# A change to a kernel

A Trainium2 kernel in raw Bass. Each change is traced through the code before it is run; then its result is given, and at the end why.

## The inputs

From the reference program:

~~~python
D_MODEL = 1024
BATCH = 1
SEQ = 512
DEPTH = 1
DEC_BATCH = 1
DEC_SEQ = 64
PAST_LEN = 256
CHUNK = 64
HEAD_DIM = 64
A_HEADS = 8
A_KV_HEADS = 2
A_GROUP = A_HEADS // A_KV_HEADS
WINDOW = 128
WIN_CHUNKS = WINDOW // CHUNK
B_HEADS = 8
FOX_BLOCK = 128
ROPE_THETA = 10000.0
ATTN_SCALE = HEAD_DIM ** -0.5
A_Q = A_HEADS * HEAD_DIM
A_KV = A_KV_HEADS * HEAD_DIM
B_W = B_HEADS * HEAD_DIM
IN_COLS = A_Q + 2 * A_KV + 3 * B_W + B_HEADS + 2 * D_MODEL
PEER_HEADS = 8
N_SUBKEYS = 128
N_EXPERTS = N_SUBKEYS * N_SUBKEYS
PEER_TOPK = 16
PEER_KEY_DIM = 256
PEER_HALF = PEER_KEY_DIM // 2
PEER_BLOCK = 128
RMS_EPS = 1e-6
FGATE_BIAS_INIT = 3.0
kernel_name = 'hybrid_swa_fox_peer_stream_step'
_drawn_inputs = setup_inputs
def setup_inputs(seed: int = 0) -> dict:
    key = jax.random.key(seed)
    ks = jax.random.split(key, 20)
    f32 = jnp.float32
    def nrm(k, shape, scale):
        return jax.random.normal(k, shape, f32) * scale
    swa_rows = min(WINDOW, PAST_LEN)
    return {
        'x_prompt': nrm(ks[0], (BATCH, SEQ, D_MODEL), 1.0),
        'x_sample': nrm(ks[1], (DEC_BATCH, DEC_SEQ, D_MODEL), 1.0),
        'cache_swa_k': nrm(ks[2], (DEPTH, DEC_BATCH, swa_rows, A_KV_HEADS, HEAD_DIM), 1.0),
        'cache_swa_v': nrm(ks[3], (DEPTH, DEC_BATCH, swa_rows, A_KV_HEADS, HEAD_DIM), 1.0),
        'cache_fox_k': nrm(ks[4], (DEPTH, DEC_BATCH, PAST_LEN, B_HEADS, HEAD_DIM), 1.0),
        'cache_fox_v': nrm(ks[5], (DEPTH, DEC_BATCH, PAST_LEN, B_HEADS, HEAD_DIM), 1.0),
        'cache_fox_logf': jax.nn.log_sigmoid(FGATE_BIAS_INIT + nrm(ks[6], (DEPTH, DEC_BATCH, PAST_LEN, B_HEADS), 0.5)),
        'g_mix': 1.0 + nrm(ks[7], (DEPTH, D_MODEL), 0.02),
        'w_in': nrm(ks[8], (DEPTH, D_MODEL, IN_COLS), D_MODEL ** -0.5),
        'b_fgate': FGATE_BIAS_INIT + nrm(ks[9], (DEPTH, B_HEADS), 0.1),
        'sinks': nrm(ks[10], (DEPTH, A_HEADS), 0.5),
        'w_a_out': nrm(ks[11], (DEPTH, A_Q, D_MODEL), A_Q ** -0.5),
        'w_b_out': nrm(ks[12], (DEPTH, B_W, D_MODEL), B_W ** -0.5),
        'w_out': nrm(ks[13], (DEPTH, D_MODEL, D_MODEL), D_MODEL ** -0.5),
        'g_ffn': 1.0 + nrm(ks[14], (DEPTH, D_MODEL), 0.02),
        'w_pq': nrm(ks[15], (DEPTH, D_MODEL, PEER_HEADS * PEER_KEY_DIM), D_MODEL ** -0.5),
        'peer_sub_keys': nrm(ks[16], (DEPTH, PEER_HEADS, 2, N_SUBKEYS, PEER_HALF), PEER_HALF ** -0.5),
        'peer_u': nrm(ks[17], (DEPTH, N_EXPERTS, D_MODEL), D_MODEL ** -0.5),
        'peer_v': nrm(ks[18], (DEPTH, N_EXPERTS, D_MODEL), 0.2),
        'g_final': 1.0 + nrm(ks[19], (D_MODEL,), 0.02),
    }
def setup_inputs(seed=0):
    import zlib
    import numpy as np
    out = dict(_drawn_inputs(seed))
    spreads = {}
    factors = {'cache_fox_logf': 44.352, 'g_mix': 2.846, 'sinks': 64.0, 'g_ffn': 11.28, 'g_final': 7.998}
    for name, (base, spread) in spreads.items():
        noise = np.random.default_rng([zlib.crc32(name.encode()), seed]).standard_normal(out[name].shape)
        drawn = base * np.exp(spread * noise) if base else spread * noise
        out[name] = __import__('jax').numpy.asarray(drawn.astype(out[name].dtype))
    for name, factor in factors.items():
        out[name] = (out[name] * factor).astype(out[name].dtype)
    return out
~~~

## The kernel

This version passes the check below. Parts that the changes do not touch are left out, as marked.

~~~python
from contextlib import ExitStack
import numpy as np
import concourse.bass as bass
from concourse import mybir
ALU = mybir.AluOpType
ACT = mybir.ActivationFunctionType
AX_X = mybir.AxisListType.X
F32 = mybir.dt.float32
U32 = mybir.dt.uint32
P = 128
D = 1024
KC = D // P
SEQ, DEC, PAST = 512, 64, 256
HD = 64
HEADS = 8
KV = 2
GRP = HEADS // KV
WINDOW = 128
SCALE = HD ** -0.5
EPS = 1e-6
MASKED = -1e30
REPLACED = -3e38
TILES = 5
ROWS = [P, P, P, P, DEC]
PART = {"A": (0, 1), "B": (2, 3, 4)}
TOKENS = {"A": 256, "B": 320}
TOPK = 16
NSUB = 128
GROUP = TOPK
RING = 8
DIAGS = 4
GROUPS_A = 2 * HEADS
GROUPS = GROUPS_A + 2 * HEADS + HEADS // 2
UNROLLED = 24
RATE_A, RATE_B = 1.75, 1.26
ATTENTION_COST, SELECT_COST = 1.0, 0.75
PROJ = [("qa", 0), ("qa", 1), ("kv", 0), ("qb", 0), ("qb", 1), ("kb", 0), ("kb", 1), ("vb", 0), ("vb", 1)]
PC = 256
STAGED = ("qa", "kv", "qb", "kb")
VECTOR_SLOTS = (3, 7, 11, 15)
STAGES = 4
BANKS = 4
TRI = 896
C_IDENT, C_CAUSAL, C_FOLD, C_COS, C_SIN, C_IOTA, C_END = 0, 128, 256, 512, 672, 832, 848
def part_of(t):
    return "A" if t in PART["A"] else "B"
def column_of(t):
    return P * (t - PART[part_of(t)][0])
def group_place(g):
    if g < GROUPS_A:
        return g % 2, g // 2
    n = g - GROUPS_A
    return (2 + n // HEADS, n % HEADS) if n < 2 * HEADS else (4, 2 * (n - 2 * HEADS))
def slots_of_pe(g):
    return [j for j in range(GROUP) if g >= GROUPS_A or j not in VECTOR_SLOTS]
def pe_before(g):
    n = len(VECTOR_SLOTS)
    if isinstance(g, int) and g < GROUPS_A:
        return g * (GROUP - n)
    return g * GROUP - GROUPS_A * n
def branches(part):
    return [(t, br) for br in ("swa", "fox") for t in PART[part]]
def units(part):
    return [(t, br, h) for t, br in branches(part) for h in range(HEADS)]
def branch_number(t, br):
    return (branches("A") + branches("B")).index((t, br))
def unit_number(t, br, h):
    return branch_number(t, br) * HEADS + h
def attention_items(part):
    n = len(units(part))
    out = ([], [], [])
    for v in range(n + 2):
        here = out[0 if v < n // 2 else 1 if v < n // 2 + 2 else 2]
        here.append((("att", part, v), ATTENTION_COST))
        if v >= 9 and (v - 9) % 8 == 0:
            here.append((("ytr",) + branches(part)[(v - 9) // 8], 1.0))
    return out
def gate_items(part, b):
    us = TOKENS[part] * 4 / 2400
    return [(("gate", part, m, w), us * (KC if w < 2 else KC // 2)) for m in range(KC) for w in (b, b + 2)]
def output_items(part):
    out = []
    for q in range(4):
        for t in PART[part]:
            out.append((("wout", part, q, t), KC * 256 * 4 / 2400))
            if q == 3:
                out.append((("norm", 5 + t), 2.0))
    return out
def project_items(part):
    once = {4: [("norm", 2)], 8: [("norm", 3)], 11: [("norm", 4)], 14: [("forget", t) for t in range(TILES)],
            17: [("logf",)], 20: [("cumulate",)]} if part == "A" else {}
    out, waiting = [], None
    for n, (c, half) in enumerate(PROJ):
        for t in PART[part]:
            out.append((("proj", n, t), KC * PC * 4 / 2400))
            if waiting:
                out.append((("tr",) + waiting, 0.5))
                if waiting == ("kv", PART[part][-1]):
                    first = len(out)
            last = half == 1 or c == "kv"
            waiting = (c, t) if last and c in STAGED else None
    early, late = out[:first], out[first:]
    for n, items in sorted(once.items(), reverse=True):
        where = early if n < first else late
        at = n + 1 if n < first else n + 1 - first
        where[at:at] = [(i, 0.5) for i in items]
    return early, late
def interleave(a, b):
    out, n = [], 0
    for k, item in enumerate(a):
        out.append(item)
        while n < len(b) * (k + 1) // len(a):
            out.append(b[n])
            n += 1
    return out
def front_items(part):
    early, late = project_items(part)
    window, change, forget = attention_items(part)
    return (early + interleave(late, window) + change + interleave(gate_items(part, 0), forget) +
            gate_items(part, 1) + output_items(part))
def select_items(g):
    return [("score", g), ("halves", g), ("sums", g), ("places", g), ("weights", g)]
def plan():
    before = [("norm", 0), ("norm", 1)] + [i for i, _ in front_items("A")]
    before += [("query", "A", 0, 0), ("query", "A", 0, 1)]
    before += select_items(0) + select_items(1)
    rest = front_items("B")
    for h in range(HEADS):
        rest += [(("query", "B", h, p), KC * TOKENS["B"] * 4 / 2400) for p in range(2)]
        for g in (GROUPS_A + h, GROUPS_A + HEADS + h):
            rest += [(i, SELECT_COST) for i in select_items(g)]
        if h % 2 == 0:
            rest.append((("even", h // 2), 0.4))
        else:
            rest += [(i, SELECT_COST) for i in select_items(GROUPS_A + 2 * HEADS + h // 2)]
    slots = {}
    budget = 0.0
    for s in range(UNROLLED):
        for j in range(2, GROUP):
            here = slots.setdefault((s, j), [])
            if j < 4 and s % 2 == 0 and s // 2 + 1 < HEADS:
                here.append(("query", "A", s // 2 + 1, j - 2))
                budget -= KC * TOKENS["A"] * 4 / 2400
            if 5 <= j < 15 and j % 2 and s + 2 < GROUPS_A:
                here.append(select_items(s + 2)[(j - 5) // 2])
            if s in (18, 19) and j == 4:
                here.append(("norm", 10 + s - 18))
            budget = min(budget + (RATE_A if s <= GROUPS_A else RATE_B), 3.0)
            while budget > 0 and rest:
                if rest[0][0][0] == "score" and (s, j) <= (GROUPS_A - 3, 13):
                    break
                item, cost = rest.pop(0)
                here.append(item)
                budget -= cost
    slots.setdefault((UNROLLED - 1, GROUP - 1), []).extend(i for i, _ in rest)
    return before, slots
def jobs_of(item):
    kind = item[0]
    if kind == "norm" and item[1] < 10:
        return [("nt", item[1], 0), ("nt", item[1], 1)]
    if kind in ("proj", "forget", "tr", "gate", "wout", "query", "even", "score"):
        return [item]
    if kind == "cumulate":
        return [("cumulate", 0), ("cumulate", 1)]
    if kind == "ytr":
        return [item]
    if kind == "att":
        _, part, v = item
        us = units(part)
        out = []
        if v < len(us):
            out.append(("scores",) + us[v])
        if 0 <= v - 1 < len(us):
            out.append(("pt",) + us[v - 1])
        if 0 <= v - 2 < len(us):
            out.append(("values",) + us[v - 2])
        return out
    return []
def weight_piece(item):
    if item[0] == "gate":
        return ("merge", item[1], KC * (item[3] % 2) + item[2])
    if item[0] == "wout":
        return ("wout", item[1], item[2])
    if item[0] == "query":
        return ("query", item[1], item[2])
    if item[0] == "proj":
        return ("proj", part_of(item[2]), item[1])
    return None
def layer(nc, x_prompt, x_sample, w_proj, w_forget, w_merge, w_out, w_pq, sub_keys,
# ... lines 190 to 192 left out
    before, slots = plan()
# ... lines 194 to 199 left out
    for item in order:
        for job in jobs_of(item):
            jobs[job] = len(jobs)
    pieces, last_job = {}, {}
    for item in order:
        w = weight_piece(item)
        if w:
            pieces.setdefault(w, len(pieces))
            last_job[w] = jobs_of(item)[-1]
    selects = [i[1] for i in order if i[0] == "score"]
    select_number = {g: n for n, g in enumerate(selects)}
    plain = [g for g in selects if group_place(g)[0] != 4]
    paired = [g for g in selects if group_place(g)[0] == 4]
# ... lines 213 to 216 left out
    with ExitStack() as ctx:
        def sb(name, shape, dt=F32):
            return ctx.enter_context(nc.sbuf_tensor(name, shape, dt))
        def sem(name):
            return ctx.enter_context(nc.semaphore(name))
# ... lines 222 to 226 left out
        hT = {"A": sb("hT_A", [P, KC, 256]), "B": sb("hT_B", [P, KC, 320])}
# ... lines 228 to 232 left out
        h2 = {"A": sb("h2_A", [P, 2, D]), "B": kk[:, 0:3072].rearrange("p (t d) -> p t d", d=D)}
        va = sb("va", [P, TILES, KV * HD])
        vb = sb("vb", [P, TILES, HEADS * HD])
# ... lines 236 to 243 left out
        w_ring = sb("w_ring", [P, 2, 2048])
# ... lines 245 to 270 left out
        fold = const[:, C_FOLD:C_FOLD + 2 * P].rearrange("p (w n) -> p w n", w=2)
# ... lines 272 to 282 left out
        logf = sb("logf", [P, TILES, HEADS])
# ... lines 284 to 289 left out
        diag = sb("diag", [P, DIAGS, P])
# ... lines 291 to 300 left out
        bank = [ctx.enter_context(nc.psum_tensor(f"bank{i}", [P, 512], F32)) for i in range(BANKS)]
        summed = [[ctx.enter_context(nc.psum_tensor(f"summed{a}{b}", [P, 512], F32)) for b in range(2)]
# ... lines 303 to 307 left out
        cache_loaded = sem("cache_loaded")
        keys_loaded = sem("keys_loaded")
        g_loaded = sem("g_loaded")
        w_loaded = [sem(f"w_loaded{i}") for i in range(2)]
        x_loaded = sem("x_loaded")
        squares_summed = sem("squares_summed")
        mean_ready = sem("mean_ready")
# ... lines 315 to 326 left out
        outputs_stored = sem("outputs_stored")
# ... lines 328 to 334 left out
        v_free = sem("v_free")
        v_taken = sem("v_taken")
        gelu_ready = sem("gelu_ready")
        weights_ready = sem("weights_ready")
        diag_ready = sem("diag_ready")
        collected = sem("collected")
        def bank_of(job):
            return bank[jobs[job] % BANKS]
        def full(eng, job):
            n = jobs[job]
            eng.wait_ge(bank_full[n % BANKS], n // BANKS + 1)
        def used(eng, job):
            n = jobs[job]
            eng.wait_ge(bank_used[n % BANKS], n // BANKS + 1)
        def release(job):
            return bank_used[jobs[job] % BANKS]
        def piece_ap(w):
            return w_ring[:, pieces[w] % 2, :]
        def x_of(t):
            return x_part[part_of(t)][:, t - PART[part_of(t)][0], :]
        def h2_of(t):
            return h2[part_of(t)][:, t - PART[part_of(t)][0], :]
        def key_span(t, br):
            if br == "swa":
                if t == 4:
                    return kaT_s, 0, [(P, cache_va[:, :]), (DEC, va[0:DEC, 4, :])]
                first = max(t - 1, 0)
                return kaT, P * first, [(P, va[:, i, :]) for i in range(first, t + 1)]
            if t == 4:
                return kbT_s, 0, [(P, cache_vb[:, 0, :]), (P, cache_vb[:, 1, :]), (DEC, vb[0:DEC, 4, :])]
            return kbT, 0, [(P, vb[:, i, :]) for i in range(t + 1)]
        def group_x(g, offset=None):
            return x_part["B"][:, offset, :] if offset is not None else x_of(group_place(g)[0])
        def group_h(g, offset=None):
            return h2["B"][:, offset, :] if offset is not None else h2_of(group_place(g)[0])
        def stage_stores(c, t):
            return int(c == "kb" or (c == "kv" and t >= 3))
        def stores_of_stage(b, upto=None):
            keys = [k for k, n in staged_number.items() if n % STAGES == b and (upto is None or n < upto)]
            return 16 * sum(stage_stores(*k) for k in keys)
        block = ctx.enter_context(nc.Block())
        @block.sync
        def _(sp):
            def load_x_tmp(t):
                if t >= 2:
                    sp.wait_ge(normed, t - 1)
                src = x_prompt[P * t:P * t + P, :] if t < 4 else x_sample
                sp.dma_start(x_tmp[0:ROWS[t], t % 2, :], src).then_inc(x_tmp_loaded[t % 2], 16)
            by_number = sorted(pieces, key=pieces.get)
            def load_piece(n):
                kind, part, i = by_number[n]
                if n >= 2:
                    full(sp, last_job[by_number[n - 2]])
                src = {"proj": w_proj, "merge": w_merge, "wout": w_out, "query": w_pq}[kind][i]
                sp.dma_start(w_ring[:, n % 2, 0:src.shape[1]], src).then_inc(w_loaded[n % 2], 16)
            load_x_tmp(0)
            sp.dma_start(g_row[:], g_mix.partition_broadcast(P)).then_inc(g_loaded, 16)
            sp.dma_start(const[:], consts).then_inc(const_loaded, 16)
            load_x_tmp(1)
            load_piece(0)
# ... lines 395 to 399 left out
            load_x_tmp(4)
            sp.dma_start(w_f, w_forget).then_inc(cache_loaded, 16)
            for dst, src in ((bias_f[:], b_fgate.partition_broadcast(P)), (sink[:], sinks.partition_broadcast(P)),
                             (tri, tri_d), (cache_f[:], fox_logf), (kaT_s[:, 0:WINDOW], swa_kT),
                             (kbT_s[:, :, 0:PAST], fox_kT), (cache_va[:], swa_v), (cache_vb[:], fox_v)):
                sp.dma_start(dst, src).then_inc(cache_loaded, 16)
            for dst, src in ((s_swa_k, swa_k), (s_swa_v, swa_v)):
                sp.dma_start(dst[0:WINDOW - DEC, :], src[DEC:WINDOW, :]).then_inc(outputs_stored, 16)
            for n, w in enumerate(by_number):
                kind, part, i = w
# ... lines 410 to 412 left out
                if n == len(PROJ):
                    sp.dma_start(keysT[:], sub_keys).then_inc(keys_loaded, 16)
                    sp.wait_ge(normed, 5)
                    sp.dma_start(g_row[:], g_ffn.partition_broadcast(P)).then_inc(g_loaded, 16)
                former, part = by_number[n - 1][0:2]
                if former == "merge" and by_number[n - 1][2] == 2 * KC - 1:
                    used(sp, ("gate", part, KC - 1, 3))
                    for t in PART[part]:
                        if t < 4:
                            sp.dma_start(x_of(t), x_prompt[P * t:P * t + P, :]).then_inc(x_loaded, 16)
                        else:
                            for half in range(2):
                                sp.dma_start(x_of(t)[DEC * half:DEC * half + DEC, :], x_sample).then_inc(x_loaded, 16)
                if w == ("query", "B", 0):
                    sp.wait_ge(normed, 10)
                    sp.dma_start(g_row[:], g_final.partition_broadcast(P)).then_inc(g_loaded, 16)
            for t in range(TILES):
                sp.wait_ge(normed, 11 + t)
                dst = y_prompt[P * t:P * t + P, :] if t < 4 else y_sample
                sp.dma_start(dst, h2_of(t)[0:ROWS[t], :]).then_inc(y_stored, 16)
            sp.wait_ge(y_stored, 16 * TILES)
        @block.gpsimd
        def _(pool):
            def copy_indices(g, dst, number, looped=False):
                nc.gpsimd.tensor_copy(dst, experts[:, bass.ds(g * GROUP, GROUP)]).then_inc(idx_copied, 1)
                pool.wait_ge(idx_copied, number)
                if looped:
                    pool.sem_inc(paced, 1)
            def gather(table, ring, landed, idx, j, looped):
                if looped:
                    pool.sem_inc(paced, 1)
                nc.gpsimd.indirect_dma_start(
                    ring[:, j % RING, :], None, table,
                    bass.IndirectOffsetOnAxis(idx[:, j:j + 1], 0)).then_inc(landed[j % RING], 16)
            def gather_u(g, par, j, looped=False):
                pool.wait_ge(u_free, g * GROUP + (j + 1))
                gather(peer_u, u_ring, u_landed, idx_u[:, par, :], j, looped)
            def gather_v(g, par, j, looped=False):
                if looped:
                    pool.wait_ge(v_free, pe_before(g) + (j + 1 - RING))
                elif g * GROUP + j >= RING:
                    g0, j0 = divmod(g * GROUP + j - RING, GROUP)
                    if j0 in slots_of_pe(g0):
                        pool.wait_ge(v_free, pe_before(g0) + slots_of_pe(g0).index(j0) + 1)
                    else:
                        pool.wait_ge(v_taken, len(VECTOR_SLOTS) * g0 + VECTOR_SLOTS.index(j0) + 1)
                gather(peer_v, v_ring, v_landed, idx_v[:, par, :], j, looped)
            for g in range(UNROLLED):
                pool.wait_ge(selected, select_number[g] + 1)
                copy_indices(g, idx_u[:, g % 2, :], max(2 * g, 1))
                if g:
                    copy_indices(g - 1, idx_v[:, (g - 1) % 2, :], 2 * g + 1)
                for j in range(GROUP):
                    gather_u(g, g % 2, j)
                    if g:
                        gather_v(g - 1, (g - 1) % 2, j)
            pool.wait_ge(selected, GROUPS)
            with pool.Fori(0, (GROUPS - UNROLLED) // 2) as p:
                for par in range(2):
# ... lines 472 to 482 left out
        def _(pe):
            def take_bank(job):
                n = jobs[job]
                if n >= BANKS:
                    pe.wait_ge(bank_used[n % BANKS], n // BANKS)
                return bank_of(job)
            def done(ins, job):
                ins.then_inc(bank_full[jobs[job] % BANKS], 1)
            def front(item):
                kind = item[0]
                w = weight_piece(item)
                if w:
                    pe.wait_ge(w_loaded[pieces[w] % 2], 16 * (pieces[w] // 2 + 1))
                if kind == "norm" and item[1] < 10:
                    n = item[1]
                    t = n % 5
                    src = h_tmp[:, t % 2, :] if n < 5 else h2_of(t)
                    pe.wait_ge(normed, n + 1)
                    for half in range(2):
                        job = ("nt", n, half)
# ... lines 503 to 518 left out
                elif kind == "forget":
                    t = item[1]
                    if t == 0:
                        pe.wait_ge(cache_loaded, 16 * 9)
                    used(pe, ("nt", t, 1))
                    ps = take_bank(item)
# ... lines 525 to 529 left out
                elif kind == "tr":
                    _, c, t = item
                    for n, (name, _half) in enumerate(PROJ):
                        if name == c and c in ("qa", "kv"):
                            pe.wait_ge(roped, rope_number[("proj", n, t)] + 1)
                        elif name == c:
                            used(pe, ("proj", n, t))
# ... lines 537 to 627 left out
            def attention(item):
                _, part, v = item
                us = units(part)
                if v < len(us):
                    t, br, h = us[v]
                    r, c = ROWS[t], column_of(t)
                    kT, first, blocks = key_span(t, br)
                    n = sum(b[0] for b in blocks)
                    if v == 0:
                        for pt in PART[part]:
                            for cc in ("qa", "kv"):
                                used(pe, ("tr", cc, pt))
                    if v == len(us) // 2:
                        for pt in PART[part]:
                            for cc in ("qb", "kb"):
                                used(pe, ("tr", cc, pt))
                            for piece in (7, 8):
                                used(pe, ("proj", piece, pt))
                        used(pe, ("cumulate", 1))
                    job = ("scores", t, br, h)
                    ps = take_bank(job)
                    if br == "swa":
                        lo = HD * (h // GRP)
                        mm = nc.tensor.matmul(ps[0:r, 0:n], qT[part][lo:lo + HD, h % GRP, c:c + r],
                                              kT[lo:lo + HD, first:first + n], start=True, stop=True)
                    else:
                        lo = HD * (h % 2)
                        nc.tensor.matmul(ps[0:r, 0:n], qT[part][lo:lo + HD, 4 + h // 2, c:c + r],
                                         kT[lo:lo + HD, h // 2, 0:n], start=True, stop=False)
                        fs = negF_s if t == 4 else negF
                        mm = nc.tensor.matmul(ps[0:r, 0:n], ident[0:HEADS, h:h + 1].broadcast_to([HEADS, r]),
                                              fs[:, 0:n], start=False, stop=True)
                    done(mm, job)
                if 0 <= v - 1 < len(us):
                    t, br, h = us[v - 1]
                    r = ROWS[t]
                    job = ("pt", t, br, h)
                    used(pe, ("scores", t, br, h))
                    ps = take_bank(job)
                    for b, (kn, _v) in enumerate(key_span(t, br)[2]):
                        mm = nc.tensor.transpose(ps[0:kn, P * b:P * b + r], probs[0:r, P * b:P * b + kn],
                                                 ident[0:r, 0:r])
                    done(mm, job)
                if 0 <= v - 2 < len(us):
                    t, br, h = us[v - 2]
                    r = ROWS[t]
                    job = ("values", t, br, h)
                    used(pe, ("pt", t, br, h))
                    ps = take_bank(job)
                    blocks = key_span(t, br)[2]
                    col = HD * (h // GRP if br == "swa" else h)
                    for b, (kn, values) in enumerate(blocks):
                        mm = nc.tensor.matmul(ps[0:r, 0:HD], probsT[0:kn, P * b:P * b + r],
                                              values[:, col:col + HD], start=(b == 0), stop=(b == len(blocks) - 1))
                    done(mm, job)
            def expert_sum(g, par, j):
# ... lines 684 to 687 left out
                if n == 0:
                    pe.wait_ge(collected, g + 1)
                pe.wait_ge(diag_ready, pe_before(g) + (n + 1))
                pe.wait_ge(v_landed[j % RING], g * (2 * 16) + 16 * (j // RING + 1))
                for c in range(2):
                    mm = nc.tensor.matmul(summed[par][c][:], diag[:, n % DIAGS, :],
                                          v_ring[:, j % RING, 512 * c:512 * c + 512],
                                          start=(n == 0), stop=(j == mine[-1]))
                mm.then_inc(v_free, 1)
            pe.wait_ge(const_loaded, 16)
            for item in before:
                front(item)
# ... lines 700 to 712 left out
        def _(act):
            def copy_out(job, dst, src, scale=1.0):
                nc.scalar.activation(dst, src, ACT.Copy, scale=scale).then_inc(release(job), 1)
            def front(item):
                kind = item[0]
                if kind == "norm":
# ... lines 719 to 726 left out
                    else:
                        if n < 10:
                            used(act, ("wout", part_of(t), 3, t))
                        else:
                            last = [g for g in range(GROUPS) if group_place(g)[0] == t][-1]
                            act.wait_ge(collected, 2 + last + 1)
                            act.wait_ge(v_taken, len(VECTOR_SLOTS) * GROUPS_A)
                        src, dst = x_of(t), h2_of(t)
                    nc.scalar.activation(dst, src, ACT.Square, accum_out=stat[0:r, 0, n:n + 1]).then_inc(
                        squares_summed, 1)
                    act.wait_ge(mean_ready, n + 1)
                    nc.scalar.activation(stat[0:r, 2, n:n + 1], stat[0:r, 1, n:n + 1], ACT.Sqrt).then_inc(
                        root_ready, 1)
                    if n < 10:
                        c = column_of(t)
                        for half in range(2):
                            job = ("nt", n, half)
                            full(act, job)
                            src = bank_of(job)[:].rearrange("p (b n) -> p b n", b=4)[:, :, 0:ROWS[t]]
                            copy_out(job, hT[part_of(t)][:, 4 * half:4 * half + 4, c:c + ROWS[t]], src)
                elif kind == "proj":
                    _, n, t = item
                    c, half = PROJ[n]
                    r = ROWS[t]
                    if c == "vb":
                        full(act, item)
                        copy_out(item, vb[0:r, t, PC * half:PC * half + PC], bank_of(item)[0:r, 0:PC])
                        if half:
                            used(act, item)
                            dst = p_fox_v[P * t:P * t + P, :] if t < 4 else s_fox_v
                            act.dma_start(dst, vb[0:r, t, :]).then_inc(outputs_stored, 16)
                elif kind == "tr":
                    _, c, t = item
# ... lines 760 to 765 left out
                    if c == "kv" and t >= 3:
# ... lines 767 to 769 left out
                        dst = p_swa_v if t == 3 else s_swa_v[WINDOW - DEC:WINDOW, :]
                        act.dma_start(dst, va[0:r, t, :]).then_inc(outputs_stored, 16)
                    src = bank_of(item)[:].rearrange("p (b n) -> p b n", b=4)[:, :, 0:r]
                    if c in ("qa", "qb"):
# ... lines 774 to 781 left out
                elif kind == "logf":
# ... lines 783 to 786 left out
                    act.wait_ge(logf_step, 5)
                    act.dma_start(p_logf.rearrange("(t p) h -> p t h", p=P), logf[:, 0:4, :]).then_inc(
                        outputs_stored, 16)
                    act.dma_start(s_logf, logf[0:DEC, 4, :]).then_inc(outputs_stored, 16)
# ... lines 791 to 832 left out
                elif kind == "gate" and item[3] < 2:
# ... lines 834 to 836 left out
                    if m > 0 or w4 == 1:
                        former = (m - 1, w4 + 2) if m else (KC - 1, 2)
                        used(act, ("gate", part) + former)
                    nc.scalar.activation(gate_sig[:, 0:n], bank_of(item)[:, 0:n], ACT.Sigmoid).then_inc(
                        release(item), 1)
                elif kind == "query":
# ... lines 843 to 868 left out
            def gelu(g, par):
                act.wait_ge(u_free, g * GROUP + (RING + GROUP))
                nc.scalar.activation(gelu_sb[:, par, :], dots_sb[:, par, :], ACT.Gelu).then_inc(gelu_ready, 1)
            def diagonal(g, par, n, fold_of):
                if n == 0:
                    act.wait_ge(weights_ready, g + 1)
                if not isinstance(g, int) or pe_before(g) + n >= DIAGS:
                    act.wait_ge(v_free, pe_before(g) + (n + 1 - DIAGS))
                if not isinstance(g, int):
                    act.sem_inc(paced_scalar, 1)
                j = slots_of_pe(g)[n] if isinstance(g, int) else n
                nc.scalar.activation(diag[:, n % DIAGS, :], fold[:, fold_of, :], ACT.Copy,
                                     scale=weights_sb[:, par, j:j + 1]).then_inc(diag_ready, 1)
            act.wait_ge(const_loaded, 16)
            for item in before:
# ... lines 884 to 902 left out
                diagonal(GROUPS - 1, 1, j, 1)
            for item in finals:
                front(item)
            act.wait_ge(outputs_stored, 16 * (2 + 5 + 2 + 2))
            for b in range(STAGES):
                act.wait_ge(stage_stored[b], stores_of_stage(b))
        @block.vector
        def _(dve):
            chain = [0]
            def step(ins):
                chain[0] += 1
                ins.then_inc(vector_chain, 1)
                return chain[0]
            def behind(n):
                dve.wait_ge(vector_chain, n)
            def front(item):
# ... lines 919 to 938 left out
                elif kind == "forget":
                    t = item[1]
                    full(dve, item)
                    nc.vector.tensor_copy(raw_f[0:ROWS[t], t, :], bank_of(item)[0:ROWS[t], 0:HEADS]).then_inc(
                        release(item), 1)
                elif kind == "logf":
# ... lines 945 to 948 left out
                    behind(step(nc.vector.tensor_tensor(z3, raw_f[:], bias_f[:].unsqueeze(1).broadcast_to(
                        [P, TILES, HEADS]), ALU.add)))
                    nc.vector.scalar_tensor_tensor(na, z, -1.0, z, ALU.mult, ALU.min).then_inc(logf_step, 1)
                    dve.wait_ge(logf_step, 2)
                    nc.vector.tensor_scalar(u, e, 1.0, None, ALU.add).then_inc(logf_step, 1)
# ... lines 954 to 960 left out
                    nc.vector.scalar_tensor_tensor(logf[:].rearrange("p t h -> p (t h)"), z, 0.0, ln,
                                                   ALU.min, ALU.subtract).then_inc(logf_step, 1)
                elif kind == "cumulate":
                    for i, dst in ((0, negF), (1, negF_s)):
# ... lines 965 to 967 left out
                                                ALU.mult).then_inc(release(job), 1)
                elif kind == "att":
                    attention(item)
                elif kind == "ytr":
                    _, t, br = item
                    r = ROWS[t]
                    b = branch_number(t, br) % 2
# ... lines 975 to 1043 left out
                def table(a):
                    return a[0:r, t, :].unsqueeze(1).broadcast_to([r, 2 * heads, HD // 2])
                def halves(a):
                    return a[0:r, 0:w].rearrange("p (a b) -> p a b", b=HD // 2)
# ... lines 1048 to 1058 left out
            def attention(item):
                _, part, v = item
                us = units(part)
                if part == "A" and v == 0:
                    dve.wait_ge(cache_loaded, 16 * 9)
                    behind(step(nc.vector.tensor_scalar(neg_sink[:], sink[:], -1.0, None, ALU.mult)))
                if v < len(us):
                    t, br, h = us[v]
                    r = ROWS[t]
                    b = branch_number(t, br) % 2
                    n = sum(x[0] for x in key_span(t, br)[2])
                    job = ("scores", t, br, h)
                    ps = bank_of(job)
                    dst = negm[0:r, b, h:h + 1]
                    full(dve, job)
                    if br == "swa":
                        if t == 0:
                            behind(step(nc.vector.memset(ps[0:HD, HD:P], MASKED)))
                        elif t < 4:
                            step(nc.vector.memset(ps[0:HD, 3 * HD:4 * HD], MASKED))
                            behind(step(nc.vector.memset(ps[HD:P, 0:HD], MASKED)))
                        behind(step(nc.vector.tensor_reduce(dst, ps[0:r, 0:n], AX_X, ALU.max, negate=True)))
                        nc.vector.tensor_tensor(dst, dst, neg_sink[0:r, h:h + 1], ALU.min).then_inc(rowmax_ready, 1)
                    else:
                        last = ps[0:r, n - r:n]
                        behind(step(nc.vector.tensor_tensor(last, last, causal[0:r, 0:r], ALU.add)))
                        nc.vector.tensor_reduce(dst, ps[0:r, 0:n], AX_X, ALU.max, negate=True).then_inc(
                            rowmax_ready, 1)
                if 0 <= v - 2 < len(us):
                    t, br, h = us[v - 2]
                    r = ROWS[t]
                    job = ("values", t, br, h)
                    full(dve, job)
                    if h == 0 and v - 2 > 0:
                        full(dve, ("ytr",) + us[v - 3][0:2])
                    nc.vector.tensor_copy(y_rows[0:r, HD * h:HD * h + HD], bank_of(job)[0:r, 0:HD]).then_inc(
                        release(job), 1)
# ... lines 1096 to 1152 left out
            def dot(g, par, j, h_rows):
                dve.wait_ge(u_landed[j % RING], g * (2 * 16) + 16 * (j // RING + 1))
                u = u_ring[:, j % RING, :]
                nc.vector.scalar_tensor_tensor(u, u, 1.0, h_rows, ALU.mult, ALU.mult,
                                               accum_out=dots_sb[:, par, j:j + 1]).then_inc(u_free, 1)
            def weigh(g, par):
                dve.wait_ge(gelu_ready, g + 1)
                nc.vector.tensor_tensor(weights_sb[:, par, :], gelu_sb[:, par, :],
                                        gates[:, bass.ds(g * GROUP, GROUP)], ALU.mult).then_inc(weights_ready, 1)
            def collect(g, par, rows):
                dve.wait_ge(v_free, pe_before(g + 1))
                dve.wait_ge(collected, g + 2)
                if isinstance(g, int) and g <= GROUPS_A:
                    early = len([j for j in VECTOR_SLOTS if j < 8]) if g + 1 < GROUPS_A else 0
                    dve.wait_ge(v_taken, len(VECTOR_SLOTS) * min(g + 1, GROUPS_A) + early)
                for c in range(2):
                    o = rows[:, 512 * c:512 * c + 512]
                    ins = nc.vector.tensor_tensor(o, o, summed[par][c][:], ALU.add)
                ins.then_inc(collected, 1)
            def add_rows(g, j, rows):
                n = len(VECTOR_SLOTS) * g + VECTOR_SLOTS.index(j)
                dve.wait_ge(weights_ready, g + 1)
                dve.wait_ge(v_landed[j % RING], g * (2 * 16) + 16 * (j // RING + 1))
                dve.wait_ge(collected, 2 + (g - 1 if j <= 8 and g else g))
                if n:
                    dve.wait_ge(v_taken, n)
                nc.vector.scalar_tensor_tensor(rows, v_ring[:, j % RING, :], weights_sb[:, g % 2, j:j + 1], rows,
                                               ALU.mult, ALU.add).then_inc(v_taken, 1)
            step(nc.vector.memset(q_odd[:], 0.0))
            step(nc.vector.memset(raw_f[:], 0.0))
# ... lines 1183 to 1188 left out
            for s in range(UNROLLED):
                for j in range(GROUP):
                    dot(s, s % 2, j, group_h(s))
                    if j == 0 and s >= 1:
                        weigh(s - 1, (s - 1) % 2)
                    if j in VECTOR_SLOTS and 1 <= s <= GROUPS_A:
                        add_rows(s - 1, j, group_x(s - 1))
                    if j == 8 and s >= 2:
                        collect(s - 2, s % 2, group_x(s - 2))
# ... lines 1198 to 1220 left out
    half = HD // 2
# ... lines 1222 to 1230 left out
def kernel(x_prompt, x_sample, cache_swa_k, cache_swa_v, cache_fox_k, cache_fox_v, cache_fox_logf, g_mix, w_in,
# ... lines 1232 to 1234 left out
    def rows_in(w, k=KC):
        return np.asarray(w).reshape(k, P, -1).transpose(1, 0, 2)
    w = rows_in(w_in[0])
    c, d, e = 2304, 2312, 3336
    def cut(array, n):
        s = array.reshape(P, array.shape[1], -1, n).transpose(2, 0, 1, 3)
        return s.reshape(s.shape[0], P, -1)
# ... lines 1242 to 1264 left out
    args = [nc.dram_tensor(k, v.shape, mybir.dt.from_np(v.dtype), kind="ExternalInput").ap()
            for k, v in arrays.items()]
    args += [nc.dram_tensor(f"out_{i}", s, F32, kind="ExternalOutput").ap() for i, s in enumerate(outs)]
# ... lines 1268 to 1274 left out
~~~

## The check

Each version is built for the chip and then run in the instruction-level simulator with its race detector on. The run must end, and the outputs must be finite and agree with the reference within bounds. A version can fail by a data race, a semaphore race, a deadlock, NaN or inf, wrong values, a read of memory that it has not written, or a refusal by the build. The simulator fills memory that was never written with NaN and refuses most reads of bytes that still belong to an earlier tile.

## Change 1, to the kernel above

~~~diff
--- before.py
+++ after.py
@@ -34,11 +34,12 @@
 UNROLLED = 24
 RATE_A, RATE_B = 1.75, 1.26
 ATTENTION_COST, SELECT_COST = 1.0, 0.75
+VECTOR_SLOTS, VECTOR_SLOTS_LATE = (2, 5, 7, 11, 13), (7, 15)
 PROJ = [("qa", 0), ("qa", 1), ("kv", 0), ("qb", 0), ("qb", 1), ("kb", 0), ("kb", 1), ("vb", 0), ("vb", 1)]
 PC = 256
 STAGED = ("qa", "kv", "qb", "kb")
-VECTOR_SLOTS = (3, 7, 11, 15)
 STAGES = 4
+OUTPUTS_STORED = 2 + 2 + TILES + 2
 BANKS = 4
 TRI = 896
 C_IDENT, C_CAUSAL, C_FOLD, C_COS, C_SIN, C_IOTA, C_END = 0, 128, 256, 512, 672, 832, 848
@@ -51,13 +52,16 @@
         return g % 2, g // 2
     n = g - GROUPS_A
     return (2 + n // HEADS, n % HEADS) if n < 2 * HEADS else (4, 2 * (n - 2 * HEADS))
+def slots_of_dve(g):
+    return () if g >= GROUPS_A else VECTOR_SLOTS if g < GROUPS_A - 3 else VECTOR_SLOTS_LATE
 def slots_of_pe(g):
-    return [j for j in range(GROUP) if g >= GROUPS_A or j not in VECTOR_SLOTS]
+    return [j for j in range(GROUP) if j not in slots_of_dve(g)]
+def dve_before(g):
+    return sum(len(slots_of_dve(i)) for i in range(min(g, GROUPS_A)))
 def pe_before(g):
-    n = len(VECTOR_SLOTS)
-    if isinstance(g, int) and g < GROUPS_A:
-        return g * (GROUP - n)
-    return g * GROUP - GROUPS_A * n
+    return g * GROUP - (dve_before(g) if isinstance(g, int) else dve_before(GROUPS_A))
+def diag_slot(g, n):
+    return (n - dve_before(g if isinstance(g, int) else GROUPS_A)) % DIAGS
 def branches(part):
     return [(t, br) for br in ("swa", "fox") for t in PART[part]]
 def units(part):
@@ -73,22 +77,26 @@
         here = out[0 if v < n // 2 else 1 if v < n // 2 + 2 else 2]
         here.append((("att", part, v), ATTENTION_COST))
         if v >= 9 and (v - 9) % 8 == 0:
-            here.append((("ytr",) + branches(part)[(v - 9) // 8], 1.0))
+            t_br = branches(part)[(v - 9) // 8]
+            here += [(("divide",) + t_br, 0.0), (("ytr",) + t_br, 1.0)]
     return out
 def gate_items(part, b):
     us = TOKENS[part] * 4 / 2400
     return [(("gate", part, m, w), us * (KC if w < 2 else KC // 2)) for m in range(KC) for w in (b, b + 2)]
 def output_items(part):
-    out = []
+    out, waiting = [], []
     for q in range(4):
         for t in PART[part]:
             out.append((("wout", part, q, t), KC * 256 * 4 / 2400))
             if q == 3:
-                out.append((("norm", 5 + t), 2.0))
-    return out
+                out.append((("norm", 5 + t), 0.0))
+                out += waiting
+                waiting = [(("nt", 5 + t), 2.0)]
+    return out + waiting
 def project_items(part):
-    once = {4: [("norm", 2)], 8: [("norm", 3)], 11: [("norm", 4)], 14: [("forget", t) for t in range(TILES)],
-            17: [("logf",)], 20: [("cumulate",)]} if part == "A" else {}
+    once = {0: [("nt", 1)], 1: [("norm", 2)], 3: [("nt", 2), ("norm", 3)], 5: [("nt", 3), ("norm", 4)],
+            7: [("nt", 4)], 14: [("forget", t) for t in range(TILES)], 17: [("logf",)],
+            20: [("cumulate",)]} if part == "A" else {}
     out, waiting = [], None
     for n, (c, half) in enumerate(PROJ):
         for t in PART[part]:
@@ -116,12 +124,13 @@
 def front_items(part):
     early, late = project_items(part)
     window, change, forget = attention_items(part)
-    return (early + interleave(late, window) + change + interleave(gate_items(part, 0), forget) +
-            gate_items(part, 1) + output_items(part))
+    first, second = gate_items(part, 0), gate_items(part, 1)
+    return (early + interleave(late, window) + change[:-1] + first[:1] + change[-1:] +
+            interleave(first[1:], forget[:-1]) + second[:1] + forget[-1:] + second[1:] + output_items(part))
 def select_items(g):
     return [("score", g), ("halves", g), ("sums", g), ("places", g), ("weights", g)]
 def plan():
-    before = [("norm", 0), ("norm", 1)] + [i for i, _ in front_items("A")]
+    before = [("norm", 0), ("norm", 1), ("nt", 0)] + [i for i, _ in front_items("A")]
     before += [("query", "A", 0, 0), ("query", "A", 0, 1)]
     before += select_items(0) + select_items(1)
     rest = front_items("B")
@@ -156,8 +165,8 @@
     return before, slots
 def jobs_of(item):
     kind = item[0]
-    if kind == "norm" and item[1] < 10:
-        return [("nt", item[1], 0), ("nt", item[1], 1)]
+    if kind == "nt":
+        return [item + (0,), item + (1,)]
     if kind in ("proj", "forget", "tr", "gate", "wout", "query", "even", "score"):
         return [item]
     if kind == "cumulate":
@@ -206,6 +215,10 @@
         if w:
             pieces.setdefault(w, len(pieces))
             last_job[w] = jobs_of(item)[-1]
+    first_of_three = pieces[("wout", "B", 0)]
+    by_number = sorted(pieces, key=pieces.get)
+    slot_of = [n % 2 if n < first_of_three else (n - first_of_three + 2) % 3 for n in range(len(pieces))]
+    turn_of = [slot_of[:n + 1].count(slot_of[n]) for n in range(len(pieces))]
     selects = [i[1] for i in order if i[0] == "score"]
     select_number = {g: n for n, g in enumerate(selects)}
     plain = [g for g in selects if group_place(g)[0] != 4]
@@ -308,7 +321,7 @@
         cache_loaded = sem("cache_loaded")
         keys_loaded = sem("keys_loaded")
         g_loaded = sem("g_loaded")
-        w_loaded = [sem(f"w_loaded{i}") for i in range(2)]
+        w_loaded = [sem(f"w_loaded{i}") for i in range(3)]
         x_loaded = sem("x_loaded")
         squares_summed = sem("squares_summed")
         mean_ready = sem("mean_ready")
@@ -349,7 +362,8 @@
         def release(job):
             return bank_used[jobs[job] % BANKS]
         def piece_ap(w):
-            return w_ring[:, pieces[w] % 2, :]
+            n = slot_of[pieces[w]]
+            return w_ring[:, n, :] if n < 2 else vb[:].rearrange("p t d -> p (t d)")[:, 0:2048]
         def x_of(t):
             return x_part[part_of(t)][:, t - PART[part_of(t)][0], :]
         def h2_of(t):
@@ -380,13 +394,16 @@
                     sp.wait_ge(normed, t - 1)
                 src = x_prompt[P * t:P * t + P, :] if t < 4 else x_sample
                 sp.dma_start(x_tmp[0:ROWS[t], t % 2, :], src).then_inc(x_tmp_loaded[t % 2], 16)
-            by_number = sorted(pieces, key=pieces.get)
             def load_piece(n):
                 kind, part, i = by_number[n]
-                if n >= 2:
-                    full(sp, last_job[by_number[n - 2]])
+                former = [m for m in range(n) if slot_of[m] == slot_of[n]]
+                if former:
+                    full(sp, last_job[by_number[former[-1]]])
+                elif slot_of[n] == 2:
+                    full(sp, ("values",) + units("B")[-1])
+                    sp.wait_ge(outputs_stored, 16 * OUTPUTS_STORED)
                 src = {"proj": w_proj, "merge": w_merge, "wout": w_out, "query": w_pq}[kind][i]
-                sp.dma_start(w_ring[:, n % 2, 0:src.shape[1]], src).then_inc(w_loaded[n % 2], 16)
+                sp.dma_start(piece_ap(by_number[n])[:, 0:src.shape[1]], src).then_inc(w_loaded[slot_of[n]], 16)
             load_x_tmp(0)
             sp.dma_start(g_row[:], g_mix.partition_broadcast(P)).then_inc(g_loaded, 16)
             sp.dma_start(const[:], consts).then_inc(const_loaded, 16)
@@ -455,7 +472,7 @@
                     if j0 in slots_of_pe(g0):
                         pool.wait_ge(v_free, pe_before(g0) + slots_of_pe(g0).index(j0) + 1)
                     else:
-                        pool.wait_ge(v_taken, len(VECTOR_SLOTS) * g0 + VECTOR_SLOTS.index(j0) + 1)
+                        pool.wait_ge(v_taken, dve_before(g0) + slots_of_dve(g0).index(j0) + 1)
                 gather(peer_v, v_ring, v_landed, idx_v[:, par, :], j, looped)
             for g in range(UNROLLED):
                 pool.wait_ge(selected, select_number[g] + 1)
@@ -492,8 +509,8 @@
                 kind = item[0]
                 w = weight_piece(item)
                 if w:
-                    pe.wait_ge(w_loaded[pieces[w] % 2], 16 * (pieces[w] // 2 + 1))
-                if kind == "norm" and item[1] < 10:
+                    pe.wait_ge(w_loaded[slot_of[pieces[w]]], 16 * turn_of[pieces[w]])
+                if kind == "nt":
                     n = item[1]
                     t = n % 5
                     src = h_tmp[:, t % 2, :] if n < 5 else h2_of(t)
@@ -690,7 +707,7 @@
                 pe.wait_ge(diag_ready, pe_before(g) + (n + 1))
                 pe.wait_ge(v_landed[j % RING], g * (2 * 16) + 16 * (j // RING + 1))
                 for c in range(2):
-                    mm = nc.tensor.matmul(summed[par][c][:], diag[:, n % DIAGS, :],
+                    mm = nc.tensor.matmul(summed[par][c][:], diag[:, diag_slot(g, n), :],
                                           v_ring[:, j % RING, 512 * c:512 * c + 512],
                                           start=(n == 0), stop=(j == mine[-1]))
                 mm.then_inc(v_free, 1)
@@ -730,20 +747,22 @@
                         else:
                             last = [g for g in range(GROUPS) if group_place(g)[0] == t][-1]
                             act.wait_ge(collected, 2 + last + 1)
-                            act.wait_ge(v_taken, len(VECTOR_SLOTS) * GROUPS_A)
+                            act.wait_ge(v_taken, dve_before(GROUPS_A))
                         src, dst = x_of(t), h2_of(t)
                     nc.scalar.activation(dst, src, ACT.Square, accum_out=stat[0:r, 0, n:n + 1]).then_inc(
                         squares_summed, 1)
                     act.wait_ge(mean_ready, n + 1)
                     nc.scalar.activation(stat[0:r, 2, n:n + 1], stat[0:r, 1, n:n + 1], ACT.Sqrt).then_inc(
                         root_ready, 1)
-                    if n < 10:
-                        c = column_of(t)
-                        for half in range(2):
-                            job = ("nt", n, half)
-                            full(act, job)
-                            src = bank_of(job)[:].rearrange("p (b n) -> p b n", b=4)[:, :, 0:ROWS[t]]
-                            copy_out(job, hT[part_of(t)][:, 4 * half:4 * half + 4, c:c + ROWS[t]], src)
+                elif kind == "nt":
+                    n = item[1]
+                    t = n % 5
+                    c = column_of(t)
+                    for half in range(2):
+                        job = ("nt", n, half)
+                        full(act, job)
+                        src = bank_of(job)[:].rearrange("p (b n) -> p b n", b=4)[:, :, 0:ROWS[t]]
+                        copy_out(job, hT[part_of(t)][:, 4 * half:4 * half + 4, c:c + ROWS[t]], src)
                 elif kind == "proj":
                     _, n, t = item
                     c, half = PROJ[n]
@@ -877,7 +896,7 @@
                 if not isinstance(g, int):
                     act.sem_inc(paced_scalar, 1)
                 j = slots_of_pe(g)[n] if isinstance(g, int) else n
-                nc.scalar.activation(diag[:, n % DIAGS, :], fold[:, fold_of, :], ACT.Copy,
+                nc.scalar.activation(diag[:, diag_slot(g, n), :], fold[:, fold_of, :], ACT.Copy,
                                      scale=weights_sb[:, par, j:j + 1]).then_inc(diag_ready, 1)
             act.wait_ge(const_loaded, 16)
             for item in before:
@@ -903,7 +922,7 @@
                 diagonal(GROUPS - 1, 1, j, 1)
             for item in finals:
                 front(item)
-            act.wait_ge(outputs_stored, 16 * (2 + 5 + 2 + 2))
+            act.wait_ge(outputs_stored, 16 * OUTPUTS_STORED)
             for b in range(STAGES):
                 act.wait_ge(stage_stored[b], stores_of_stage(b))
         @block.vector
@@ -968,7 +987,7 @@
                                                 ALU.mult).then_inc(release(job), 1)
                 elif kind == "att":
                     attention(item)
-                elif kind == "ytr":
+                elif kind == "divide":
                     _, t, br = item
                     r = ROWS[t]
                     b = branch_number(t, br) % 2
@@ -1163,14 +1182,13 @@
                 dve.wait_ge(v_free, pe_before(g + 1))
                 dve.wait_ge(collected, g + 2)
                 if isinstance(g, int) and g <= GROUPS_A:
-                    early = len([j for j in VECTOR_SLOTS if j < 8]) if g + 1 < GROUPS_A else 0
-                    dve.wait_ge(v_taken, len(VECTOR_SLOTS) * min(g + 1, GROUPS_A) + early)
+                    dve.wait_ge(v_taken, dve_before(g + 1) + len([j for j in slots_of_dve(g + 1) if j <= 8]))
                 for c in range(2):
                     o = rows[:, 512 * c:512 * c + 512]
                     ins = nc.vector.tensor_tensor(o, o, summed[par][c][:], ALU.add)
                 ins.then_inc(collected, 1)
             def add_rows(g, j, rows):
-                n = len(VECTOR_SLOTS) * g + VECTOR_SLOTS.index(j)
+                n = dve_before(g) + slots_of_dve(g).index(j)
                 dve.wait_ge(weights_ready, g + 1)
                 dve.wait_ge(v_landed[j % RING], g * (2 * 16) + 16 * (j // RING + 1))
                 dve.wait_ge(collected, 2 + (g - 1 if j <= 8 and g else g))
@@ -1191,7 +1209,7 @@
                     dot(s, s % 2, j, group_h(s))
                     if j == 0 and s >= 1:
                         weigh(s - 1, (s - 1) % 2)
-                    if j in VECTOR_SLOTS and 1 <= s <= GROUPS_A:
+                    if s and j in slots_of_dve(s - 1):
                         add_rows(s - 1, j, group_x(s - 1))
                     if j == 8 and s >= 2:
                         collect(s - 2, s % 2, group_x(s - 2))
~~~

### Trace

**1. Hunks in order.**
- Constants: `VECTOR_SLOTS` becomes five slots, `VECTOR_SLOTS_LATE` two; `OUTPUTS_STORED = 2+2+5+2 = 11`.
- `slots_of_dve`, `dve_before`, `pe_before`, `diag_slot`: the split of expert rows between PE and DVE, and the `diag` index.
- `attention_items`: ("divide") before ("ytr").
- `output_items`, `project_items`, `plan`, `jobs_of`: "nt" is split from "norm".
- `front_items`: one gate moves ahead of a "ytr", twice per part.
- `slot_of`, `turn_of`, `piece_ap`, `load_piece`, `w_loaded` (3): a third weight slot inside `vb`, from ("wout","B",0) on.
- Pool, PE, ACT and DVE: the new counts, the "nt" and "divide" branches.

**2. Counts.** Groups 0–12 give 5 slots to DVE, groups 13–15 give 2: `dve_before(13)=65`, `dve_before(16)=71`. `pe_before(1)=11`, `pe_before(13)=143`, `pe_before(14)=157`, `pe_before(16)=185`, the sums of 11s then 14s. In the loop `pe_before(g)=16g-71`; at g=23 this is 297, and integer g=23 gives the same. The change from the old 64 to 71 is consistent.

**3. `diag` slots.** Does a diagonal overwrite one still being read? ACT waits `v_free >= pe_before(g)+n+1-DIAGS`, so the slot must be the global number mod 4. That number is 16g − dve_before(g) + n, whose residue is (n − dve_before(g)) mod 4, exactly `diag_slot`. For g=1, n=0 the number is 11, slot 3; (0−5)%4=3. Old `n % DIAGS` worked because 12 and 16 are multiples of 4. Looped: (n−71)%4=(n+1)%4, and integer g≥16 uses 71 as well. Writer and reader call the same function, so they agree across the boundary.

**4. `v_ring` reuse.** `gather_v` for (g,j) waits on the occupant eight earlier.
- (1,2): occupant (0,10), a PE row. Slots of PE 0 are 0,1,3,4,6,8,9,10,…, index 7, wait `v_free>=8`. Correct.
- (1,5): occupant (0,13), DVE index 4, wait `v_taken>=5`. Correct.
- (13,5): occupant (12,13), wait 60+4+1=65, the fifth row of group 12. Correct; `g0` selects the table.
- (13,15): occupant (13,7), wait 66. Correct.
- The loop begins at v-group 23, where rows eight back are all PE.

Could DVE wait on itself? At step s it needs (s−1,j) landed. j=2, j=7 need (s−2,10), (s−2,15) from PE of the step before; j=11 needs (s−1,3), eight slots earlier; j=5, j=13 need earlier DVE rows. The weights come from `weigh` at j=0. No edge points forward.

**5. `add_rows` against `collect`.** Step s=5: add_rows(4,2), (4,5), (4,7), then collect(3) at j=8, then (4,11), (4,13). `collect(3)` waits `v_taken >= dve_before(4)+3=23`; 20+3 have been issued. For g=12: 65+1=66, with (13,7) issued before. For g=15: 71. For g=16: `dve_before(17)=71`. Rows with j>8 wait collected 2+g, rows with j<=8 wait 2+g−1 (for g=0 they wait 2), matching collects already issued. No slot equals 8. `start=(n==0)` and `stop=(j==mine[-1])` follow `slots_of_pe`: last row 15 early, 14 late. Part of `expert_sum` is left out; the visible indices are consistent. The norms of A wait for 71, the total. Closed.

**6. "nt" order.** First trip: norm0, norm1, nt0, proj(0,0), nt1, proj(0,1), norm2, proj(1,0), proj(1,1), nt2, norm3, tr qa0, proj(2,0), nt3, norm4, tr qa1, proj(2,1), nt4. `h_tmp` has two slots. Can norm n overwrite slot n%2 before PE transposed it? norm2 follows nt0, norm3 follows nt1, norm4 follows nt2. ACT's `full(act, job)` in nt(n−2) precedes its own norm n. DVE's norm lines are left out; its norm n depends on ACT's sum by `mean_ready`/`squares_summed`, and the order is retained. norm1 before nt0 uses the other slot.

Each nt precedes the proj and forget that use it: forget comes at base position 14, nt4 at 7. `jobs_of(("nt",n))` gives the same keys ("nt",n,0/1), and job order equals PE order. ACT and PE both have an "nt" branch.

`load_x_tmp(4)` waits `normed>=3`, norm2, which needs only nt0 and projections of piece 0. No cycle there.

**7. `output_items`.** Part B at q=3: wout2, norm7, wout3, norm8, nt7, wout4, norm9, nt8, nt9. Each nt follows its norm; `h2_of(t)` is distinct per t. All precede the queries. The total budget cost is unchanged, 2.0 moved from norm to nt, divide 0.0, so selection slots hardly shift.

**8. "divide" and gate move.** For A, `change` is att16, att17, divide, ytr; n=32, 17−9=8. For B, att24, att25, divide, ytr. `forget` ends divide, ytr since v=33 and 49 also satisfy the test. gate(0,0) between the divide and ytr of `change` is a w<2 gate, handled by ACT's sigmoid; gate(0,2) comes after that ytr. The second moved gate (0,1) makes ACT wait `used` of gate (7,2); that gate stands in `first[1:]`, ahead of the last divide and of gate (0,1) on all engines. The next attention unit waits `full(ytr)` in DVE, and the ytr still precedes it. The body of the DVE branch is partly left out; the printed part uses t, br only.

**9. Third weight slot.** From first_of_three the slots are 2,0,1,2,0,1. `turn_of` counts uses per slot, and PE waits 16 times that count on the slot's own semaphore. A reload waits `full` of the last job of the slot's former piece, so one DMA is in flight per semaphore, as the Trainium skill's DMA page asks. Parity of first_of_three does not matter: `former` is found from the table.

Who still uses `vb`? Fox values on PE: SP waits `full(("values",)+units("B")[-1])`, the last of them; the skill's TensorE page says matmuls complete in program order. The DRAM stores from `vb` add to `outputs_stored`: SP 2, vb 5, va 2, log 2 = 11, so waiting 176 means every one has landed. ACT's writes of `vb` precede those stores. The piece is 2048 of 2560 floats, inside the tensor. Another view of `vb` in left-out lines cannot be excluded, but none is printed.

Does the new wait block SP in a cycle? Every piece needed before the last values has a smaller number and is loaded earlier; ACT's stores belong to the items of `project_items`, and SP's own two are issued before. The x reload after the last merge is not needed for those values. Closed.

**10. Weighing.** No printed line gives a fault. The riskiest new access is the DMA into `vb`, closed by the wait on the last values job and `16 * OUTPUTS_STORED`; next comes `diag_slot`, equal to the global count mod 4. The residual risk lies in left-out lines around norm, divide and views of `vb`. The forecast is a pass.

Verdict before the run: it passes the check (chance of passing: 84 in 100).

### Result

The version passed the check.

## Why change 1 passed

A near version failed with a data race:

~~~text
RaceCondition: Single-core race (core 0)
WRITE(diag) without proper synchronization with prior op READ(diag) which is PE instruction #954, but this WRITE is only synchronized with PE instructions through #952.
Prior Instruction I-5432 :  PE Matmult out=[dt.float32@summed11_set:[[512, 128], [1, 512]]] in=[dt.float32@v_ring_set+7680:[[8192, 128], [1, 512]], dt.float32@diag_set+256:[[512, 128], [1, 128]]] start_tensor_calc=False stop_tensor_calc=True tile_size=(128, 128) tile_position=(0, 0)  update:S[v_free]++1
[cut]
~~~

From that version to this one:

~~~diff
--- before.py
+++ after.py
@@ -61,4 +61,6 @@
 def pe_before(g):
     return g * GROUP - (dve_before(g) if isinstance(g, int) else dve_before(GROUPS_A))
+def diag_slot(g, n):
+    return (n - dve_before(g if isinstance(g, int) else GROUPS_A)) % DIAGS
 def branches(part):
     return [(t, br) for br in ("swa", "fox") for t in PART[part]]
@@ -706,5 +708,5 @@
                 pe.wait_ge(v_landed[j % RING], g * (2 * 16) + 16 * (j // RING + 1))
                 for c in range(2):
-                    mm = nc.tensor.matmul(summed[par][c][:], diag[:, n % DIAGS, :],
+                    mm = nc.tensor.matmul(summed[par][c][:], diag[:, diag_slot(g, n), :],
                                           v_ring[:, j % RING, 512 * c:512 * c + 512],
                                           start=(n == 0), stop=(j == mine[-1]))
@@ -895,5 +897,5 @@
                     act.sem_inc(paced_scalar, 1)
                 j = slots_of_pe(g)[n] if isinstance(g, int) else n
-                nc.scalar.activation(diag[:, n % DIAGS, :], fold[:, fold_of, :], ACT.Copy,
+                nc.scalar.activation(diag[:, diag_slot(g, n), :], fold[:, fold_of, :], ACT.Copy,
                                      scale=weights_sb[:, par, j:j + 1]).then_inc(diag_ready, 1)
             act.wait_ge(const_loaded, 16)
~~~

The likeliest break was the four-slot `diag` ring. ACT's `diagonal` waits for `v_free` at `pe_before(g) + (n + 1 - DIAGS)`, which frees the row four earlier in the global count. The slot must therefore be that count mod 4. The old kernel gave PE 12 or 16 rows a group, multiples of 4, so `n % DIAGS` agreed. Groups 0 to 12 now give 11 and groups 13 to 15 give 14. `diag_slot` subtracts `dve_before`, and both the writer and the matmul use it.

The near version kept `n % DIAGS`. Its message names a read at `diag_set+256`, slot 2, into `summed11`, from `v_ring_set+7680`, ring slot 7, with stop set. That fits row n=10, j=15, of an odd group of 11 rows. The write is not named. Likely it is n=2 of the next group: global number 11g+13, waiting for 11g+10 completions, so covering row 11g+9 but not the read of row 11g+10. With two matmuls a row, #954 is the second of row 11g+10.

The rule comes from the code's wait and the message. In this version the row 11g+13 uses the slot of row 11g+9, which the wait covers.

The third weight slot in `vb` is held by `full(sp, ("values",) + units("B")[-1])` and `16 * OUTPUTS_STORED`.

On a chip. No chip run of this version is shown, and a pass in the simulator leaves that open.

The trace in hindsight. Step 3 decided it: it tied the slot to the global count and saw why 12 and 16 had hidden the need. Step 10 ranked the `vb` load first and `diag_slot` next; the near run shows only the `diag` failure.

One statement in step 4 is false: "j=2, j=7 need (s−2,10), (s−2,15) from PE". For v rows (14,7) and (15,7) the occupants (13,15) and (14,15) are DVE rows, since `VECTOR_SLOTS_LATE` is (7, 15). They are issued a step earlier, so no cycle follows. In step 6, "needs only nt0 and projections of piece 0" leaves out nt1: it stands ahead of norm2 in the order, and ACT waits for its banks there. Beside nt0 and proj(0,0), which stand ahead of it, it needs norm1 and an x tile loaded earlier, so no cycle follows there either.

Steps 5, 6, 8 and 9 leaned partly on left-out lines; the pass settles their doubts for the simulator.

To carry over. When a change alters how many rows per group pass through a ring guarded by a cumulative count, check that the slot index is that same count modulo the ring, on both writer and reader, across a group whose size is no multiple of the ring.
